# A change to a kernel

A Trainium2 kernel in Tile for eight cores. Each change is traced through the code before it is run; then its result is given, and at the end why.

## The inputs

From the reference program:

~~~python
D_MODEL = 1024
BATCH = 1
SEQ = 256
DEPTH = 2
EXPAND = 2
MIX_W = EXPAND * D_MODEL
A_W = MIX_W // 2
B_W = MIX_W - A_W
POOL_WINDOWS = (2, 4, 8, 16)
POOL_GROUPS = len(POOL_WINDOWS)
POOL_CH = A_W // POOL_GROUPS
CONV_K = 31
IN0_W = A_W + 2 * B_W + MIX_W
HEAD_DIM = 64
N_HEADS = D_MODEL // HEAD_DIM
ATT_W = N_HEADS * HEAD_DIM
IN1_W = 4 * ATT_W
MOBA_BLOCK = 256
MOBA_TOPK = 3
Q_CHUNK = 32
N_EVEN = (DEPTH + 1) // 2
N_ODD = DEPTH // 2
EPS = 1e-6
kernel_name = "hybrid_pool_conformer_moba_block"
_drawn_inputs = setup_float32
def setup_float32(seed: int = 0) -> dict:
    key = jax.random.key(0)
    ks = jax.random.split(key, 20)
    f32 = jnp.float32
    nrm = lambda k, shape, scale: jax.random.normal(k, shape, f32) * scale
    return {
        "x": nrm(ks[0], (BATCH, SEQ, D_MODEL), 1.0),
        "norm0_g": 1.0 + nrm(ks[1], (N_EVEN, D_MODEL), 0.05),
        "w_in0": nrm(ks[2], (N_EVEN, D_MODEL, IN0_W), D_MODEL ** -0.5),
        "pool_w": nrm(ks[3], (N_EVEN, POOL_GROUPS, POOL_CH, POOL_CH), POOL_CH ** -0.5),
        "pool_scale": 1.0 + nrm(ks[4], (N_EVEN, A_W), 0.1),
        "conv_w": nrm(ks[5], (N_EVEN, CONV_K, B_W), CONV_K ** -0.5),
        "conv_b": nrm(ks[6], (N_EVEN, B_W), 0.02),
        "cnorm_g": 1.0 + nrm(ks[7], (N_EVEN, B_W), 0.05),
        "cnorm_b": nrm(ks[8], (N_EVEN, B_W), 0.02),
        "w_out0": nrm(ks[9], (N_EVEN, MIX_W, D_MODEL), 0.5 * MIX_W ** -0.5),
        "norm1_g": 1.0 + nrm(ks[10], (N_ODD, D_MODEL), 0.05),
        "w_in1": nrm(ks[11], (N_ODD, D_MODEL, IN1_W), D_MODEL ** -0.5),
        "q_norm_g": 1.0 + nrm(ks[12], (N_ODD, HEAD_DIM), 0.05),
        "k_norm_g": 1.0 + nrm(ks[13], (N_ODD, HEAD_DIM), 0.05),
        "w_out1": nrm(ks[14], (N_ODD, ATT_W, D_MODEL), 0.5 * ATT_W ** -0.5),
    }
def setup_float32(seed=0):
    import zlib
    import numpy as np
    out = dict(_drawn_inputs(seed))
    spreads = {}
    factors = {'norm0_g': 3.293,
     'pool_scale': 3.115,
     'conv_b': 8.0,
     'cnorm_g': 7.703,
     'cnorm_b': 8.0,
     'norm1_g': 6.1,
     'q_norm_g': 8.0,
     'k_norm_g': 8.0}
    for name, (base, spread) in spreads.items():
        noise = np.random.default_rng([zlib.crc32(name.encode()), seed]).standard_normal(out[name].shape)
        drawn = base * np.exp(spread * noise) if base else spread * noise
        out[name] = __import__('jax').numpy.asarray(drawn.astype(out[name].dtype))
    for name, factor in factors.items():
        out[name] = (out[name] * factor).astype(out[name].dtype)
    return out
def setup_inputs():
    return {k: jnp.asarray(v).astype(jnp.bfloat16) for k, v in setup_float32(0).items()}
~~~

## The kernel

This version passes the check below.

~~~python
import numpy as np
import ml_dtypes
from concourse import mybir
import concourse.bass as bass
F16 = mybir.dt.float16
BF = mybir.dt.bfloat16
F32 = mybir.dt.float32
ALU = mybir.AluOpType
ACT = mybir.ActivationFunctionType
AX = mybir.AxisListType
CORES = ("core_a", "core_b", "hbm")
EPS = 1e-6
SC = 16.0
NEG = -1e30
def input_shard_spec():
    return {
        "pool_w": (None, ("core_a", "core_b"), None, "hbm"),
        "pool_scale": (None, CORES),
        "conv_w": (None, None, CORES),
        "conv_b": (None, CORES),
        "cnorm_g": (None, CORES),
        "cnorm_b": (None, CORES),
        "w_out0": (None, None, CORES),
        "norm1_g": (None, CORES),
        "w_out1": (None, None, CORES),
    }
def _constants():
    bf = ml_dtypes.bfloat16
    pool = np.zeros((4, 256, 256), np.float32)
    for g, w in enumerate((2, 4, 8, 16)):
        for t in range(256):
            lo = max(t + 1 - w, 0)
            pool[g, lo:t + 1, t] += 1.0 / (t + 1 - lo)
            pool[g, t, t] -= 1.0
    slopes = np.exp2(-8.0 * np.arange(1, 17, dtype=np.float32) / 16).astype(np.float32)
    ab = slopes[:, None] * np.arange(256, dtype=np.float32)[None, :]
    hi = ab.astype(bf)
    mid = (ab - hi.astype(np.float32)).astype(bf)
    lo_ = (ab - hi.astype(np.float32) - mid.astype(np.float32)).astype(bf)
    row = np.stack([hi, mid, lo_], 0).reshape(3, 8, 512).transpose(1, 0, 2).copy()
    return pool.astype(np.float16), row
def kernel(tc, ins, outs):
    nc = tc.nc
    out = outs[0]
    pool_np, row_np = _constants()
    pm_d = nc.inline_tensor(pool_np, name="cst_pm")
    row_d = nc.inline_tensor(row_np, name="cst_row")
    V, A, P, G, S = nc.vector, nc.scalar, nc.tensor, nc.gpsimd, nc.sync
    with tc.sbuf_pool(name="sb", bufs=1) as sb, tc.psum_pool(name="ps", bufs=7) as pp, \
            tc.psum_pool(name="pw", bufs=1) as pwp:
        def T(shape, dt, name):
            return sb.tile(shape, dt, name=name)
        def PS(shape, dt=F32):
            return pp.tile(shape, dt, name="psum", tag="psum")
        stall = T([128, 8, 4], F32, "stall")
        s1all = T([128, 8, 2], F32, "s1all")
        ya_all = [T([128, 8, 128], F16, f"ya_all{n}") for n in range(2)]
        yb_all = [T([128, 8, 128], F16, f"yb_all{n}") for n in range(2)]
        h1 = [T([128, 8, 128], F16, f"h1_{n}") for n in range(2)]
        y1all = [T([128, 8, 128], F16, f"y1all{n}") for n in range(2)]
        oall = [T([128, 8, 128], BF, f"oall{n}") for n in range(2)]
        bufs = [stall, s1all] + ya_all + yb_all + h1 + y1all + oall
        with tc.collective(replica_groups=[list(range(8))], shared_outs=[b[:] for b in bufs], sems=len(bufs)) as cc, \
                tc.manual_schedule():
            sems = list(cc.sems)
            def gather(dst, src, spread=False):
                r = sems.pop()
                if spread:
                    inc = cc.remote_dma_broadcast_einops(dst[:], src, remote_sem=r, repeat="R (a k) f -> S (R a) k f", sizes={"k": 8})
                else:
                    inc = cc.remote_dma_broadcast_einops(dst[:], src, remote_sem=r, repeat="R p f -> S p R f")
                cc.wait_inc(r, inc, acquire=[dst[:]])
            hs = [slice(0, 128), slice(128, 256)]
            c1 = [slice(0, 1), slice(1, 2)]
            xt = T([128, 2, 1024], BF, "xt")
            xr = ins["x"][0].rearrange("(n p) d -> p n d", p=128)
            S.dma_start(out=xt[:, :, 0:512], in_=xr[:, :, 0:512])
            pid = S.partition_id()
            rows_a = T([8, 128], BF, "rows_a")
            A.dma_start(out=rows_a[:], in_=ins["norm0_g"][0].rearrange("(k p) -> k p", p=128))
            A.dma_start(out=xt[:, :, 512:1024], in_=xr[:, :, 512:1024])
            rows_b = T([31, 128], BF, "rows_b")
            A.dma_start(out=rows_b[:], in_=ins["conv_w"][0])
            A.preload_act_table_set("silu_and_others")
            wrm = T([128, 256], BF, "wrm")
            V.memset(wrm[:], 0.0)
            pdum = pwp.tile([128, 256], F32, name="pdum")
            def warm(n):
                for _ in range(n):
                    P.matmul(pdum[:], lhsT=wrm[:, 0:128], rhs=wrm[:], start=True, stop=True, skip_group_check=True)
            idf = T([128, 128], F32, "idf")
            G.memset(idf[:], 1.0)
            G.affine_select(out=idf[:], in_=idf[:], pattern=[[-1, 128]], compare_op=ALU.is_equal, fill=0.0, base=0, channel_multiplier=1)
            idb = T([128, 128], BF, "idb")
            V.tensor_copy(idb[:], idf[:])
            zi = T([128, 164], F16, "zi")
            V.memset(zi[:], 0.0)
            idh = zi[:, 30:158]
            V.tensor_copy(idh, idf[:])
            id4 = T([128, 32], BF, "id4")
            for q in range(4):
                sl = slice(q * 32, q * 32 + 32)
                V.tensor_copy(id4[sl, :], idf[sl, sl])
            nhalf = T([128, 2], F32, "nhalf")
            V.memset(nhalf[:], -0.5)
            win = ins["w_in0"][0].rearrange("(k p) (c n) -> p k c n", p=128, c=5)
            wb = T([128, 8, 2, 128], BF, "wb")
            for lo in (0, 4):
                for c in (1, 0):
                    S.dma_start(out=wb[:, lo:lo + 4, c], in_=win[:, lo:lo + 4, 1 + c, bass.ds(pid * 128, 128)])
            wa = T([128, 8, 256], BF, "wa")
            for lo in (0, 4):
                S.dma_start(out=wa[:, lo:lo + 4], in_=win[:, lo:lo + 4, 0, bass.ds((pid // 2) * 256, 256)])
            wz = T([128, 2, 8, 128], BF, "wz")
            for j in (1, 0):
                for lo in (0, 4):
                    S.dma_start(out=wz[:, j, lo:lo + 4], in_=win[:, lo:lo + 4, 3 + j, bass.ds(pid * 128, 128)])
                if j == 1:
                    pw = T([128, 2, 128], BF, "pw")
                    S.dma_start(out=pw[:], in_=ins["pool_w"][0, 0].rearrange("(j p) e -> p j e", p=128))
                    pm = T([128, 2, 256], F16, "pm")
                    S.dma_start(out=pm[:], in_=pm_d[bass.ds(pid // 2, 1)].rearrange("o (j p) t -> p (o j) t", p=128))
            wo0 = T([128, 2, 8, 128], BF, "wo0")
            win1 = ins["w_in1"][0].rearrange("(k p) (c n) -> p k c n", p=128, c=4)
            w1 = T([128, 4, 8, 128], BF, "w1")
            wo1 = T([128, 8, 128], BF, "wo1")
            alr = T([3, 512], BF, "alr")
            def load_wo0(j):
                S.dma_start(out=wo0[:, j], in_=ins["w_out0"][0, j * 1024:(j + 1) * 1024].rearrange("(p k) d -> p k d", k=8))
            def load_w1(c, lo, gate=True):
                if gate:
                    V.memset(w1[0:1, c, lo, 0:1], 0.0)
                S.dma_start(out=w1[:, c, lo:lo + 4], in_=win1[:, lo:lo + 4, c, bass.ds(pid * 128, 128)])
            load_wo0(1)
            load_wo0(0)
            S.dma_start(out=alr[:], in_=row_d[bass.ds(pid, 1)].rearrange("o r k -> r (o k)"))
            rows_c = T([7, 128], BF, "rows_c")
            def small(j):
                if j < 5:
                    G.dma_start(out=rows_c[j:j + 1, :], in_=ins[["conv_b", "cnorm_g", "cnorm_b", "pool_scale", "norm1_g"][j]][:, :])
                else:
                    G.dma_start(out=rows_c[j:j + 1, :].rearrange("o (h d) -> o h d", h=2), in_=ins[["q_norm_g", "k_norm_g"][j - 5]][:, :].unsqueeze(1).to_broadcast([1, 2, 64]))
            for j in range(7):
                small(j)
            warm(11)
            pss = PS([128, 8], BF)
            P.transpose(pss[:], rows_a[:], idb[0:8, 0:8])
            g0 = T([128, 8], F32, "g0")
            V.tensor_scalar(out=g0[:], in0=pss[:], scalar1=1.0 / SC, scalar2=None, op0=ALU.mult)
            ssq = T([128, 2, 2], F32, "ssq")
            junk = T([128, 4, 512], BF, "junk")
            hT = T([128, 8, 256], F16, "hT")
            pst = []
            for d in range(2):
                pst.append(PS([128, 4, 256], BF))
                for k in range(4):
                    for n in range(2):
                        P.transpose(pst[d][:, k, hs[n]], xt[:, n, (d * 4 + k) * 128:(d * 4 + k + 1) * 128], idb[:])
                if d == 0:
                    warm(2)
                    psw = PS([128, 4, 8])
                    for b in range(4):
                        for q in range(4):
                            P.matmul(psw[32 * q:32 * q + 32, b], lhsT=rows_b[:, 32 * b:32 * b + 32], rhs=idb[0:31, q:q + 29:4], start=True, stop=True, skip_group_check=True)
                for n in range(2):
                    A.activation(junk[:, 2 * d + n], xt[:, n, d * 512:(d + 1) * 512], ACT.Square, scale=1.0 / 256, accum_out=ssq[:, d, n:n + 1])
                for k in range(4):
                    kx = d * 4 + k
                    V.tensor_scalar(out=hT[:, kx], in0=pst[d][:, k], scalar1=g0[:, kx:kx + 1], scalar2=None, op0=ALU.mult)
            ms = T([128, 2], F32, "ms")
            V.scalar_tensor_tensor(out=ms[:], in0=ssq[:, 0], scalar=4 * EPS / (SC * SC), in1=ssq[:, 1], op0=ALU.add, op1=ALU.add)
            r0h = T([128, 2], F32, "r0h")
            G.tensor_tensor(out=r0h[:], in0=ms[:], in1=nhalf[:], op=ALU.pow)
            pidg = G.partition_id()
            xc = T([128, 2, 128], BF, "xc")
            G.tensor_copy(xc[:], xt[:, :, bass.ds(pidg * 128, 128)])
            mkq = T([128, 4, 128], BF, "mkq")
            G.memset(mkq[:], 0.0)
            G.affine_select(out=mkq[:, 2:4], in_=mkq[:, 2:4], pattern=[[0, 2], [1, 128]], compare_op=ALU.is_ge, fill=NEG, base=0, channel_multiplier=-1)
            mqk = T([128, 2, 2, 128], BF, "mqk")
            G.memset(mqk[:], 0.0)
            G.affine_select(out=mqk[:, :, 1], in_=mqk[:, :, 1], pattern=[[0, 2], [-1, 128]], compare_op=ALU.is_ge, fill=NEG, base=0, channel_multiplier=1)
            w4 = T([128, 8, 4], BF, "w4")
            V.tensor_copy(w4[:].rearrange("p i b -> p b i"), psw[:])
            dg = T([128, 32, 32], BF, "dg")
            def diag(lo, hi):
                V.tensor_tensor(out=dg[:, lo:hi], in0=id4[:].unsqueeze(1).to_broadcast([128, hi - lo, 32]), in1=w4[:].rearrange("p i b -> p (i b)")[:, lo:hi].unsqueeze(2).to_broadcast([128, hi - lo, 32]), op=ALU.mult)
            pbb = [PS([128, 2, 128]) for n in range(2)]
            for k in range(4):
                for n in range(2):
                    P.matmul(pbb[n][:], lhsT=hT[:, k, hs[n]], rhs=wb[:, k], start=(k == 0), stop=False, skip_group_check=True)
            for c in (1, 0):
                for k in range(4, 8):
                    for n in range(2):
                        P.matmul(pbb[n][:, c], lhsT=hT[:, k, hs[n]], rhs=wb[:, k, c], start=False, stop=(k == 7), skip_group_check=True)
            pu = [PS([128, 284]) for b in range(4)]
            diag(0, 32)
            th = T([128, 2, 128], F32, "th")
            uT = T([128, 2, 128], F16, "uT")
            for n in range(2):
                A.activation(th[:, n], pbb[n][:, 1], ACT.Tanh, scale=r0h[:, c1[n]])
            for n in range(2):
                V.tensor_scalar(out=th[:, n], in0=th[:, n], scalar1=1.0, scalar2=r0h[:, c1[n]], op0=ALU.add, op1=ALU.mult)
                V.tensor_tensor(out=uT[:, n], in0=pbb[n][:, 0], in1=th[:, n], op=ALU.mult)
            psa = []
            def aproj(j, lo, hi):
                if lo == 0:
                    psa.append(PS([128, 256]))
                for k in range(lo, hi):
                    P.matmul(psa[j][:], lhsT=wa[:, k, j * 128:(j + 1) * 128], rhs=hT[:, k], start=(k == 0), stop=(k == 7))
            warm(3)
            u4 = T([128, 4, 284], F16, "u4")
            for b in range(4):
                for n in range(2):
                    for q in range(4):
                        sl = slice(q, 158) if n == 0 else slice(30, 156 + q)
                        lo = 0 if n == 0 else 158 - q
                        P.matmul(pu[b][32 * q:32 * q + 32, lo:lo + sl.stop - sl.start], lhsT=uT[:, n, 32 * b:32 * b + 32], rhs=zi[:, sl], start=True, stop=True, skip_group_check=True)
                if b % 2 == 0:
                    V.tensor_copy(u4[:, b], pu[b][:, 0:284])
                else:
                    A.copy(u4[:, b], pu[b][:, 0:284])
            psr = PS([128, 256])
            for n in range(2):
                P.matmul(psr[:, hs[n]], lhsT=r0h[:, c1[n]].to_broadcast([128, 128]), rhs=idf[:], start=True, stop=True)
            rb = T([128, 256], F32, "rb")
            psv = PS([128, 7], BF)
            P.transpose(psv[:], rows_c[:], idb[0:7, 0:7])
            vec = T([128, 7], F32, "vec")
            V.tensor_copy(vec[:], psv[:])
            aproj(0, 0, 4)
            pc = [PS([128, 128]) for n in range(2)]
            for n in range(2):
                for i in range(8):
                    for b in range(4):
                        P.matmul(pc[n][32 * b:32 * b + 32, :], lhsT=dg[:, 4 * i + b], rhs=u4[:, b, 4 * i + n * 128:4 * i + n * 128 + 128], start=(i == 0), stop=(i == 7), skip_group_check=True)
            c16 = T([128, 2, 128], F16, "c16")
            V.tensor_scalar(out=c16[:, 0], in0=pc[0][:], scalar1=vec[:, 0:1], scalar2=None, op0=ALU.add)
            A.activation(c16[:, 1], pc[1][:], ACT.Identity, bias=vec[:, 0:1])
            pcT = [PS([128, 128], F16) for n in range(2)]
            st = T([128, 2, 2], F32, "st")
            cj = T([128, 2, 128], BF, "cj")
            for n in range(2):
                P.transpose(pcT[n][:], c16[:, n], idh)
            aproj(0, 4, 8)
            for n in range(2):
                A.activation(cj[:, n], pcT[n][:], ACT.Square, accum_out=st[:, 1, c1[n]])
            for n in (1, 0):
                V.tensor_reduce(out=st[:, 0, c1[n]], in_=pcT[n][:], axis=AX.X, op=ALU.add)
            gather(stall, st[:].rearrange("p a b -> p (a b)"))
            V.tensor_scalar(out=rb[:], in0=psr[:], scalar1=2.0, scalar2=None, op0=ALU.mult)
            cng, cnb, psc, g1, qkg = (T([128, 1], F32, nm) for nm in ("cng", "cnb", "psc", "g1", "qkg"))
            V.tensor_scalar(out=cng[:], in0=vec[:, 1:2], scalar1=32.0, scalar2=None, op0=ALU.mult)
            V.tensor_copy(cnb[:], vec[:, 2:3])
            V.tensor_scalar(out=psc[:], in0=vec[:, 3:4], scalar1=2.0 / SC, scalar2=None, op0=ALU.mult)
            V.tensor_copy(g1[:], vec[:, 4:5])
            V.scalar_tensor_tensor(out=qkg[:], in0=vec[:, 5:6], scalar=0.125, in1=vec[:, 6:7], op0=ALU.mult, op1=ALU.mult)
            load_w1(0, 0)
            load_w1(0, 4)
            load_w1(1, 0)
            z = T([128, 2, 256], F32, "z")
            sz = T([128, 2, 256], F32, "sz")
            tot = T([128, 2, 2], F32, "tot")
            qv = T([128, 1, 2], F32, "qv")
            vv = T([128, 2], F32, "vv")
            mean = T([128, 2], F32, "mean")
            rs = T([128, 2], F32, "rs")
            ln = T([128, 2, 128], F16, "ln")
            yb = T([128, 2, 128], F32, "yb")
            y = T([128, 2, 256], F16, "y")
            a16 = T([128, 2, 256], F16, "a16")
            psz = {}
            def zproj(j):
                psz[j] = PS([128, 256])
                for k in range(8):
                    P.matmul(psz[j][:], lhsT=wz[:, j, k], rhs=hT[:, k], start=(k == 0), stop=(k == 7))
            def zact(j):
                V.tensor_tensor(out=z[:, j], in0=psz[j][:], in1=rb[:], op=ALU.mult)
                A.activation(sz[:, j], z[:, j], ACT.Silu)
            zproj(1)
            zact(1)
            A.copy(a16[:, 0], psa[0][:])
            V.tensor_reduce(out=tot[:].rearrange("p a b -> p (a b)"), in_=stall[:].rearrange("p r f -> p f r"), axis=AX.X, op=ALU.add)
            V.scalar_tensor_tensor(out=qv[:, 0], in0=tot[:, 0], scalar=-1.0 / 1024, in1=tot[:, 0], op0=ALU.mult, op1=ALU.mult)
            V.tensor_scalar(out=mean[:], in0=tot[:, 0], scalar1=1.0 / 1024, scalar2=None, op0=ALU.mult)
            V.tensor_tensor(out=vv[:], in0=qv[:, 0], in1=tot[:, 1], op=ALU.add)
            V.tensor_scalar(out=vv[:], in0=vv[:], scalar1=0.0, scalar2=1024 * EPS, op0=ALU.max, op1=ALU.add)
            G.tensor_tensor(out=rs[:], in0=vv[:], in1=nhalf[:], op=ALU.pow)
            aproj(1, 0, 8)
            A.copy(a16[:, 1], psa[1][:])
            zproj(0)
            zact(0)
            b16 = T([128, 2, 128], F16, "b16")
            psb = []
            for n in range(2):
                psb.append(PS([128, 128]))
                for j in range(2):
                    P.matmul(psb[n][:], lhsT=a16[:, j, hs[n]], rhs=pw[:, j], start=(j == 0), stop=(j == 1))
            for n in range(2):
                V.tensor_scalar(out=ln[:, n], in0=pcT[n][:], scalar1=mean[:, c1[n]], scalar2=rs[:, c1[n]], op0=ALU.subtract, op1=ALU.mult)
                pt = PS([128, 128], F16)
                P.transpose(pt[:], ln[:, n], idh)
                A.activation(yb[:, n], pt[:], ACT.Silu, scale=cng[:], bias=cnb[:])
            for n in range(2):
                V.scalar_tensor_tensor(out=y[:, 1, hs[n]], in0=yb[:, n], scalar=1.0 / SC, in1=sz[:, 1, hs[n]], op0=ALU.mult, op1=ALU.mult)
                gather(yb_all[n], y[:, 1, hs[n]], True)
            for n in range(2):
                V.tensor_scalar(out=b16[:, n], in0=psb[n][:], scalar1=r0h[:, c1[n]], scalar2=None, op0=ALU.mult)
            load_w1(1, 4)
            A.preload_act_table_set("natural_log_exp_and_others")
            psy = PS([128, 256])
            for n in range(2):
                P.matmul(psy[:], lhsT=b16[:, n], rhs=pm[:, n], start=(n == 0), stop=(n == 1))
            for n in range(2):
                V.scalar_tensor_tensor(out=y[:, 0, hs[n]], in0=psy[:, hs[n]], scalar=psc[:], in1=sz[:, 0, hs[n]], op0=ALU.mult, op1=ALU.mult)
                gather(ya_all[n], y[:, 0, hs[n]], True)
            load_w1(3, 0)
            load_w1(3, 4)
            idb16 = T([128, 128], BF, "idb16")
            V.tensor_scalar(out=idb16[:], in0=idf[:], scalar1=1.0 / SC, scalar2=None, op0=ALU.mult)
            onesf = T([128, 1], F32, "onesf")
            V.memset(onesf[:], 1.0)
            ones3 = T([3, 128], BF, "ones3")
            V.memset(ones3[:], 1.0)
            v16 = T([128, 2, 2, 65], F16, "v16")
            V.memset(v16[:, :, :, 64:65], 1.0)
            qT = T([128, 2, 2, 128], F16, "qT")
            V.memset(qT[:], 0.0)
            c40 = T([128, 2], F32, "c40")
            V.memset(c40[:, 0:1], 40.0)
            V.memset(c40[:, 1:2], -float(np.log(SC)))
            x1 = T([128, 256], F32, "x1")
            x1sq = T([128, 256], F32, "x1sq")
            h1c = T([128, 256], F16, "h1c")
            s1 = T([128, 2], F32, "s1")
            ps1 = []
            warm(4)
            for n in range(2):
                p = PS([128, 128])
                ps1.append(p)
                P.matmul(p[:], lhsT=xc[:, n], rhs=idb16[:], start=True, stop=False, skip_group_check=True)
                for k in range(8):
                    P.matmul(p[:], lhsT=wo0[:, 1, k], rhs=yb_all[n][:, k], start=False, stop=False, skip_group_check=True)
            warm(2)
            for n in range(2):
                p = ps1[n]
                for k in range(8):
                    P.matmul(p[:], lhsT=wo0[:, 0, k], rhs=ya_all[n][:, k], start=False, stop=(k == 7), skip_group_check=True)
                V.tensor_scalar(out=h1c[:, hs[n]], in0=p[:], scalar1=g1[:], scalar2=None, op0=ALU.mult)
                A.activation(x1sq[:, hs[n]], p[:], ACT.Square)
                gather(h1[n], h1c[:, hs[n]])
            ps2 = PS([128, 2])
            for n in range(2):
                P.matmul(ps2[:, c1[n]], lhsT=x1sq[:, hs[n]], rhs=onesf[:], start=True, stop=True)
            V.tensor_copy(s1[:], ps2[:])
            gather(s1all, s1[:])
            for c, lo in ((2, 0), (2, 4)):
                load_w1(c, lo)
            V.memset(wo1[0:1, 0, 0:1], 0.0)
            S.dma_start(out=wo1[:], in_=ins["w_out1"][0].rearrange("(p k) d -> p k d", k=8))
            for n in range(2):
                V.tensor_copy(x1[:, hs[n]], ps1[n][:])
            warm(12)
            t1 = T([128, 2], F32, "t1")
            et1 = T([128, 2], F32, "et1")
            lt = T([128, 2], F32, "lt")
            r1 = T([128, 2], F32, "r1")
            qsq = T([128, 2, 256], F32, "qsq")
            qm = T([128, 2, 4], F32, "qm")
            qr = T([128, 2, 4], F32, "qr")
            qk16 = T([128, 2, 2, 128], F16, "qk16")
            ex = T([128, 2, 128], F32, "ex")
            sz1 = T([128, 2, 128], F32, "sz1")
            kT = T([128, 256], F16, "kT")
            nm = T([128, 2, 2], BF, "nm")
            rl = T([128, 2, 2], F32, "rl")
            y1 = T([128, 2, 128], F16, "y1")
            y1T = T([128, 2, 128], F16, "y1T")
            o16 = T([128, 2, 128], BF, "o16")
            pT = [T([128, n + 1, 2, 128], F16, f"pT{n}") for n in range(2)]
            pq, pz, pv, pt, pS, pe, po, pf = ({} for _ in range(8))
            def row1():
                V.tensor_reduce(out=t1[:], in_=s1all[:].rearrange("p r f -> p f r"), axis=AX.X, op=ALU.add)
                V.tensor_scalar(out=t1[:], in0=t1[:], scalar1=1.0 / 1024, scalar2=EPS / (SC * SC), op0=ALU.mult, op1=ALU.add)
                V.tensor_scalar(out=et1[:], in0=t1[:], scalar1=EPS, scalar2=None, op0=ALU.mult)
                A.activation(lt[:], t1[:], ACT.Ln)
                A.activation(r1[:], lt[:], ACT.Exp, scale=-0.5)
            def qkproj(n):
                pq[n] = PS([128, 2, 128])
                for k in range(8):
                    P.matmul(pq[n][:], lhsT=h1[n][:, k], rhs=w1[:, 0:2, k], start=(k == 0), stop=(k == 7))
            def proj1(n, d, c):
                d[n] = PS([128, 128])
                for k in range(8):
                    P.matmul(d[n][:], lhsT=h1[n][:, k], rhs=w1[:, c, k], start=(k == 0), stop=(k == 7))
            def n_sq(n):
                A.activation(qsq[:, n], pq[n][:].rearrange("p a b -> p (a b)"), ACT.Square)
            def n_red(n):
                V.tensor_reduce(out=qm[:, n], in_=qsq[:, n].rearrange("p (a d) -> p a d", d=64), axis=AX.X, op=ALU.add)
            def n_ln(n):
                A.activation(qm[:, n], qm[:, n], ACT.Ln, scale=1.0 / 64, bias=et1[:, c1[n]])
            def n_exp(n):
                A.activation(qr[:, n], qm[:, n], ACT.Exp, scale=-0.5)
            def n_mul(n):
                V.tensor_tensor(
                    out=qk16[:, n].rearrange("p c (h d) -> p (c h) d", d=64),
                    in0=pq[n][:].rearrange("p c (h d) -> p (c h) d", d=64),
                    in1=qr[:, n].unsqueeze(2).to_broadcast([128, 4, 64]), op=ALU.mult)
            def qktr_pe(n):
                pt[n] = PS([128, 2, 128], F16)
                for a in range(2):
                    P.transpose(pt[n][:, a], qk16[:, n, a], idh)
            def qktr_ev(n):
                A.copy(kT[:, hs[n]], pt[n][:, 1])
                for h in range(2):
                    sl = slice(h * 64, h * 64 + 64)
                    V.tensor_scalar(out=qT[sl, n, h], in0=pt[n][sl, 0], scalar1=qkg[sl], scalar2=None, op0=ALU.mult)
            def s_pre(n):
                w = 128 * (n + 1)
                pS[n] = PS([128, 2, w])
                P.matmul(pS[n][:], lhsT=idb[:], rhs=mqk[:, :, 1 - n:2].rearrange("p h a b -> p h (a b)"), start=True, stop=False, skip_group_check=True)
                P.matmul(pS[n][:], lhsT=ones3[:], rhs=alr[:].rearrange("r (h k) -> r h k", h=2)[:, :, 0:w], start=False, stop=False, skip_group_check=True)
            def s_mm(n):
                for h in range(2):
                    P.matmul(pS[n][:, h], lhsT=qT[:, n, h], rhs=kT[:, 0:128 * (n + 1)], start=False, stop=(h == 1), skip_group_check=True)
            def s_max(n):
                V.tensor_reduce(out=nm[:, n], in_=pS[n][:], axis=AX.X, op=ALU.max, negate=True)
            def e_pre(n):
                pe[n] = PS([128, n + 1, 2, 128])
                P.matmul(pe[n][:].rearrange("p j h q -> p (j h) q"), lhsT=idb[:], rhs=mkq[:, 2 - 2 * n:4], start=True, stop=False, skip_group_check=True)
                for j in range(n + 1):
                    for h in range(2):
                        P.matmul(pe[n][:, j, h], lhsT=alr[:, h * 256 + j * 128:h * 256 + (j + 1) * 128], rhs=ones3[:], start=False, stop=False, skip_group_check=True)
            def e_mm(n):
                for j in range(n + 1):
                    P.matmul(pe[n][:, j], lhsT=kT[:, hs[j]], rhs=qT[:, n], start=False, stop=False, skip_group_check=True)
            def e_max(n):
                for j in range(n + 1):
                    for h in range(2):
                        P.matmul(pe[n][:, j, h], lhsT=nm[:, n, h:h + 1].to_broadcast([128, 128]), rhs=idb[:], start=False, stop=True, skip_group_check=True)
                A.activation(pT[n][:], pe[n][:], ACT.Exp)
            def vcopy(n):
                A.activation(v16[:, n, :, 0:64], pv[n][:].rearrange("p (h d) -> p h d", d=64), ACT.Copy, scale=r1[:, c1[n]])
            def zrelu(n):
                A.activation(ex[:, n], pz[n][:], ACT.Relu, scale=r1[:, c1[n]], bias=c40[:, 0:1])
            def zsig():
                A.activation(ex[:], ex[:], ACT.Exp, scale=-1.0, bias=c40[:, 0:1])
                A.activation(ex[:], ex[:], ACT.Ln, bias=1.0)
                A.activation(ex[:], ex[:], ACT.Exp, scale=-1.0, bias=c40[:, 1:2])
            def zmul(n):
                V.scalar_tensor_tensor(out=sz1[:, n], in0=pz[n][:], scalar=r1[:, c1[n]], in1=ex[:, n], op0=ALU.mult, op1=ALU.mult)
            def pvmm(n):
                po[n] = PS([128, 2, 65])
                for h in range(2):
                    for j in range(n + 1):
                        P.matmul(po[n][:, h], lhsT=pT[n][:, j, h], rhs=v16[:, j, h], start=(j == 0), stop=(j == n))
            def y1out(n):
                V.reciprocal(rl[:, n].unsqueeze(2), po[n][:, :, 64:65])
                for h in range(2):
                    V.scalar_tensor_tensor(out=y1[:, n, h * 64:(h + 1) * 64], in0=po[n][:, h, 0:64], scalar=rl[:, n, h:h + 1], in1=sz1[:, n, h * 64:(h + 1) * 64], op0=ALU.mult, op1=ALU.mult)
            def y1send(n):
                py = PS([128, 128], F16)
                P.transpose(py[:], y1[:, n], idh)
                V.tensor_copy(y1T[:, n], py[:])
                gather(y1all[n], y1T[:, n], True)
            def out_pre(n):
                pf[n] = PS([128, 128])
                P.matmul(pf[n][:], lhsT=x1[:, hs[n]], rhs=idf[:], start=True, stop=False)
            def outproj(n):
                for k in range(8):
                    P.matmul(pf[n][:], lhsT=y1all[n][:, k], rhs=wo1[:, k], start=False, stop=(k == 7))
                V.tensor_scalar(out=o16[:, n], in0=pf[n][:], scalar1=SC, scalar2=None, op0=ALU.mult)
                gather(oall[n], o16[:, n])
                S.dma_start(out=out[0, n * 128:(n + 1) * 128, :], in_=oall[n][:].rearrange("p r c -> p (r c)"))
            row1()
            qkproj(0)
            n_sq(0)
            n_red(0)
            qkproj(1)
            n_ln(0)
            n_sq(1)
            n_exp(0)
            n_red(1)
            n_mul(0)
            proj1(0, pz, 3)
            s_pre(0)
            e_pre(0)
            qktr_pe(0)
            proj1(1, pz, 3)
            n_ln(1)
            n_exp(1)
            n_mul(1)
            qktr_ev(0)
            qktr_pe(1)
            s_pre(1)
            s_mm(0)
            qktr_ev(1)
            e_mm(0)
            s_max(0)
            s_mm(1)
            zrelu(0)
            zrelu(1)
            s_max(1)
            e_max(0)
            proj1(0, pv, 2)
            vcopy(0)
            e_pre(1)
            e_mm(1)
            zsig()
            zmul(0)
            pvmm(0)
            y1out(0)
            e_max(1)
            proj1(1, pv, 2)
            vcopy(1)
            y1send(0)
            zmul(1)
            out_pre(0)
            out_pre(1)
            pvmm(1)
            y1out(1)
            y1send(1)
            warm(2)
            outproj(0)
            outproj(1)
~~~

## The check

Each version is built for the chip and then run in the instruction-level simulator with its race detector on. The run must end, and the outputs must be finite and agree with the reference within bounds. A version can fail by a data race, a semaphore race, a deadlock, NaN or inf, wrong values, a read of memory that it has not written, or a refusal by the build. The simulator fills memory that was never written with NaN and refuses most reads of bytes that still belong to an earlier tile. Tile gives a tile its slot at its first write; tiles of one tag take their slots in the order in which the code first writes them, while other ready work may be reordered; a deadlock over slots is found when the kernel is built.

## Change 1, to the kernel above

~~~diff
--- before.py
+++ after.py
@@ -103,6 +103,10 @@
                 V.tensor_copy(id4[sl, :], idf[sl, sl])
             nhalf = T([128, 2], F32, "nhalf")
             V.memset(nhalf[:], -0.5)
+            onesf = T([128, 1], F32, "onesf")
+            V.memset(onesf[:], 1.0)
+            ones3 = T([3, 128], BF, "ones3")
+            V.memset(ones3[:], 1.0)
             win = ins["w_in0"][0].rearrange("(k p) (c n) -> p k c n", p=128, c=5)
             wb = T([128, 8, 2, 128], BF, "wb")
             for lo in (0, 4):
@@ -134,14 +138,14 @@
             load_wo0(1)
             load_wo0(0)
             S.dma_start(out=alr[:], in_=row_d[bass.ds(pid, 1)].rearrange("o r k -> r (o k)"))
-            rows_c = T([7, 128], BF, "rows_c")
-            def small(j):
-                if j < 5:
-                    G.dma_start(out=rows_c[j:j + 1, :], in_=ins[["conv_b", "cnorm_g", "cnorm_b", "pool_scale", "norm1_g"][j]][:, :])
-                else:
-                    G.dma_start(out=rows_c[j:j + 1, :].rearrange("o (h d) -> o h d", h=2), in_=ins[["q_norm_g", "k_norm_g"][j - 5]][:, :].unsqueeze(1).to_broadcast([1, 2, 64]))
-            for j in range(7):
-                small(j)
+            load_w1(0, 0, False)
+            rows_d = T([1, 128], BF, "rows_d")
+            G.dma_start(out=rows_d[:], in_=ins["conv_b"][:, :])
+            rows_c = T([6, 128], BF, "rows_c")
+            for j, nm_ in enumerate(["cnorm_g", "cnorm_b", "pool_scale", "norm1_g"]):
+                G.dma_start(out=rows_c[j:j + 1, :], in_=ins[nm_][:, :])
+            for j, nm_ in enumerate(["q_norm_g", "k_norm_g"]):
+                G.dma_start(out=rows_c[4 + j:5 + j, :].rearrange("o (h d) -> o h d", h=2), in_=ins[nm_][:, :].unsqueeze(1).to_broadcast([1, 2, 64]))
             warm(11)
             pss = PS([128, 8], BF)
             P.transpose(pss[:], rows_a[:], idb[0:8, 0:8])
@@ -151,24 +155,29 @@
             junk = T([128, 4, 512], BF, "junk")
             hT = T([128, 8, 256], F16, "hT")
             pst = []
+            psw = None
+            def evict(k):
+                V.tensor_scalar(out=hT[:, k], in0=pst[k // 2][:, k % 2], scalar1=g0[:, k:k + 1], scalar2=None, op0=ALU.mult)
             for d in range(2):
-                pst.append(PS([128, 4, 256], BF))
-                for k in range(4):
+                for k in range(4 * d, 4 * d + 4):
+                    if k % 2 == 0:
+                        pst.append(PS([128, 2, 256], BF))
                     for n in range(2):
-                        P.transpose(pst[d][:, k, hs[n]], xt[:, n, (d * 4 + k) * 128:(d * 4 + k + 1) * 128], idb[:])
+                        P.transpose(pst[k // 2][:, k % 2, hs[n]], xt[:, n, k * 128:(k + 1) * 128], idb[:])
                 if d == 0:
-                    warm(2)
-                    psw = PS([128, 4, 8])
+                    psw = PS([128, 33])
                     for b in range(4):
                         for q in range(4):
-                            P.matmul(psw[32 * q:32 * q + 32, b], lhsT=rows_b[:, 32 * b:32 * b + 32], rhs=idb[0:31, q:q + 29:4], start=True, stop=True, skip_group_check=True)
+                            P.matmul(psw[32 * q:32 * q + 32, 8 * b:8 * b + 8], lhsT=rows_b[:, 32 * b:32 * b + 32], rhs=idb[0:31, q:q + 29:4], start=True, stop=True, skip_group_check=True)
                 for n in range(2):
                     A.activation(junk[:, 2 * d + n], xt[:, n, d * 512:(d + 1) * 512], ACT.Square, scale=1.0 / 256, accum_out=ssq[:, d, n:n + 1])
-                for k in range(4):
-                    kx = d * 4 + k
-                    V.tensor_scalar(out=hT[:, kx], in0=pst[d][:, k], scalar1=g0[:, kx:kx + 1], scalar2=None, op0=ALU.mult)
+            P.matmul(psw[:, 32:33], lhsT=rows_d[:], rhs=ones3[0:1, 0:1], start=True, stop=True, skip_group_check=True)
+            for k in range(6):
+                evict(k)
             ms = T([128, 2], F32, "ms")
             V.scalar_tensor_tensor(out=ms[:], in0=ssq[:, 0], scalar=4 * EPS / (SC * SC), in1=ssq[:, 1], op0=ALU.add, op1=ALU.add)
+            evict(6)
+            evict(7)
             r0h = T([128, 2], F32, "r0h")
             G.tensor_tensor(out=r0h[:], in0=ms[:], in1=nhalf[:], op=ALU.pow)
             pidg = G.partition_id()
@@ -181,7 +190,9 @@
             G.memset(mqk[:], 0.0)
             G.affine_select(out=mqk[:, :, 1], in_=mqk[:, :, 1], pattern=[[0, 2], [-1, 128]], compare_op=ALU.is_ge, fill=NEG, base=0, channel_multiplier=1)
             w4 = T([128, 8, 4], BF, "w4")
-            V.tensor_copy(w4[:].rearrange("p i b -> p b i"), psw[:])
+            cbias = T([128, 1], F32, "cbias")
+            V.tensor_copy(w4[:].rearrange("p i b -> p b i"), psw[:, 0:32].rearrange("p (b i) -> p b i", b=4))
+            V.tensor_copy(cbias[:], psw[:, 32:33])
             dg = T([128, 32, 32], BF, "dg")
             def diag(lo, hi):
                 V.tensor_tensor(out=dg[:, lo:hi], in0=id4[:].unsqueeze(1).to_broadcast([128, hi - lo, 32]), in1=w4[:].rearrange("p i b -> p (i b)")[:, lo:hi].unsqueeze(2).to_broadcast([128, hi - lo, 32]), op=ALU.mult)
@@ -197,67 +208,70 @@
             diag(0, 32)
             th = T([128, 2, 128], F32, "th")
             uT = T([128, 2, 128], F16, "uT")
+            zir = T([128, 2, 164], F16, "zir")
             for n in range(2):
                 A.activation(th[:, n], pbb[n][:, 1], ACT.Tanh, scale=r0h[:, c1[n]])
-            for n in range(2):
-                V.tensor_scalar(out=th[:, n], in0=th[:, n], scalar1=1.0, scalar2=r0h[:, c1[n]], op0=ALU.add, op1=ALU.mult)
-                V.tensor_tensor(out=uT[:, n], in0=pbb[n][:, 0], in1=th[:, n], op=ALU.mult)
+                V.tensor_scalar(out=zir[:, n], in0=zi[:], scalar1=r0h[:, c1[n]], scalar2=None, op0=ALU.mult)
+            for n in range(2):
+                V.scalar_tensor_tensor(out=uT[:, n], in0=th[:, n], scalar=1.0, in1=pbb[n][:, 0], op0=ALU.add, op1=ALU.mult)
             psa = []
             def aproj(j, lo, hi):
                 if lo == 0:
                     psa.append(PS([128, 256]))
                 for k in range(lo, hi):
                     P.matmul(psa[j][:], lhsT=wa[:, k, j * 128:(j + 1) * 128], rhs=hT[:, k], start=(k == 0), stop=(k == 7))
-            warm(3)
+            aproj(0, 0, 4)
+            warm(1)
             u4 = T([128, 4, 284], F16, "u4")
             for b in range(4):
                 for n in range(2):
                     for q in range(4):
                         sl = slice(q, 158) if n == 0 else slice(30, 156 + q)
                         lo = 0 if n == 0 else 158 - q
-                        P.matmul(pu[b][32 * q:32 * q + 32, lo:lo + sl.stop - sl.start], lhsT=uT[:, n, 32 * b:32 * b + 32], rhs=zi[:, sl], start=True, stop=True, skip_group_check=True)
+                        P.matmul(pu[b][32 * q:32 * q + 32, lo:lo + sl.stop - sl.start], lhsT=uT[:, n, 32 * b:32 * b + 32], rhs=zir[:, n, sl], start=True, stop=True, skip_group_check=True)
                 if b % 2 == 0:
                     V.tensor_copy(u4[:, b], pu[b][:, 0:284])
                 else:
                     A.copy(u4[:, b], pu[b][:, 0:284])
-            psr = PS([128, 256])
-            for n in range(2):
-                P.matmul(psr[:, hs[n]], lhsT=r0h[:, c1[n]].to_broadcast([128, 128]), rhs=idf[:], start=True, stop=True)
-            rb = T([128, 256], F32, "rb")
-            psv = PS([128, 7], BF)
-            P.transpose(psv[:], rows_c[:], idb[0:7, 0:7])
-            vec = T([128, 7], F32, "vec")
-            V.tensor_copy(vec[:], psv[:])
-            aproj(0, 0, 4)
+            aproj(0, 4, 8)
             pc = [PS([128, 128]) for n in range(2)]
             for n in range(2):
                 for i in range(8):
                     for b in range(4):
                         P.matmul(pc[n][32 * b:32 * b + 32, :], lhsT=dg[:, 4 * i + b], rhs=u4[:, b, 4 * i + n * 128:4 * i + n * 128 + 128], start=(i == 0), stop=(i == 7), skip_group_check=True)
             c16 = T([128, 2, 128], F16, "c16")
-            V.tensor_scalar(out=c16[:, 0], in0=pc[0][:], scalar1=vec[:, 0:1], scalar2=None, op0=ALU.add)
-            A.activation(c16[:, 1], pc[1][:], ACT.Identity, bias=vec[:, 0:1])
+            V.tensor_scalar(out=c16[:, 0], in0=pc[0][:], scalar1=cbias[:], scalar2=None, op0=ALU.add)
+            A.activation(c16[:, 1], pc[1][:], ACT.Identity, bias=cbias[:])
+            idb16 = T([128, 128], BF, "idb16")
+            V.tensor_scalar(out=idb16[:], in0=idf[:], scalar1=1.0 / SC, scalar2=None, op0=ALU.mult)
             pcT = [PS([128, 128], F16) for n in range(2)]
             st = T([128, 2, 2], F32, "st")
             cj = T([128, 2, 128], BF, "cj")
             for n in range(2):
                 P.transpose(pcT[n][:], c16[:, n], idh)
-            aproj(0, 4, 8)
-            for n in range(2):
-                A.activation(cj[:, n], pcT[n][:], ACT.Square, accum_out=st[:, 1, c1[n]])
-            for n in (1, 0):
-                V.tensor_reduce(out=st[:, 0, c1[n]], in_=pcT[n][:], axis=AX.X, op=ALU.add)
+            A.activation(cj[:, 0], pcT[0][:], ACT.Square, accum_out=st[:, 1, 0:1])
+            V.tensor_reduce(out=st[:, 0, 1:2], in_=pcT[1][:], axis=AX.X, op=ALU.add)
+            V.tensor_reduce(out=st[:, 0, 0:1], in_=pcT[0][:], axis=AX.X, op=ALU.add)
+            A.activation(cj[:, 1], pcT[1][:], ACT.Square, accum_out=st[:, 1, 1:2])
             gather(stall, st[:].rearrange("p a b -> p (a b)"))
+            load_w1(0, 4)
+            load_w1(1, 0)
+            load_w1(1, 4)
+            psr = PS([128, 256])
+            for n in range(2):
+                P.matmul(psr[:, hs[n]], lhsT=r0h[:, c1[n]].to_broadcast([128, 128]), rhs=idf[:], start=True, stop=True)
+            rb = T([128, 256], F32, "rb")
+            psv = PS([128, 6], BF)
+            P.transpose(psv[:], rows_c[:], idb[0:6, 0:6])
+            vec = T([128, 6], F32, "vec")
+            V.tensor_copy(vec[:], psv[:])
             V.tensor_scalar(out=rb[:], in0=psr[:], scalar1=2.0, scalar2=None, op0=ALU.mult)
             cng, cnb, psc, g1, qkg = (T([128, 1], F32, nm) for nm in ("cng", "cnb", "psc", "g1", "qkg"))
-            V.tensor_scalar(out=cng[:], in0=vec[:, 1:2], scalar1=32.0, scalar2=None, op0=ALU.mult)
-            V.tensor_copy(cnb[:], vec[:, 2:3])
-            V.tensor_scalar(out=psc[:], in0=vec[:, 3:4], scalar1=2.0 / SC, scalar2=None, op0=ALU.mult)
-            V.tensor_copy(g1[:], vec[:, 4:5])
-            V.scalar_tensor_tensor(out=qkg[:], in0=vec[:, 5:6], scalar=0.125, in1=vec[:, 6:7], op0=ALU.mult, op1=ALU.mult)
-            load_w1(0, 0)
-            load_w1(0, 4)
-            load_w1(1, 0)
+            V.tensor_scalar(out=cng[:], in0=vec[:, 0:1], scalar1=32.0, scalar2=None, op0=ALU.mult)
+            V.tensor_copy(cnb[:], vec[:, 1:2])
+            V.tensor_scalar(out=psc[:], in0=vec[:, 2:3], scalar1=2.0 / SC, scalar2=None, op0=ALU.mult)
+            V.tensor_copy(g1[:], vec[:, 3:4])
+            V.scalar_tensor_tensor(out=qkg[:], in0=vec[:, 4:5], scalar=0.125, in1=vec[:, 5:6], op0=ALU.mult, op1=ALU.mult)
             z = T([128, 2, 256], F32, "z")
             sz = T([128, 2, 256], F32, "sz")
             tot = T([128, 2, 2], F32, "tot")
@@ -288,12 +302,10 @@
             G.tensor_tensor(out=rs[:], in0=vv[:], in1=nhalf[:], op=ALU.pow)
             aproj(1, 0, 8)
             A.copy(a16[:, 1], psa[1][:])
+            b16 = T([128, 2, 128], F16, "b16")
+            psb = [PS([128, 128]) for n in range(2)]
             zproj(0)
-            zact(0)
-            b16 = T([128, 2, 128], F16, "b16")
-            psb = []
-            for n in range(2):
-                psb.append(PS([128, 128]))
+            for n in range(2):
                 for j in range(2):
                     P.matmul(psb[n][:], lhsT=a16[:, j, hs[n]], rhs=pw[:, j], start=(j == 0), stop=(j == 1))
             for n in range(2):
@@ -301,12 +313,14 @@
                 pt = PS([128, 128], F16)
                 P.transpose(pt[:], ln[:, n], idh)
                 A.activation(yb[:, n], pt[:], ACT.Silu, scale=cng[:], bias=cnb[:])
-            for n in range(2):
-                V.scalar_tensor_tensor(out=y[:, 1, hs[n]], in0=yb[:, n], scalar=1.0 / SC, in1=sz[:, 1, hs[n]], op0=ALU.mult, op1=ALU.mult)
-                gather(yb_all[n], y[:, 1, hs[n]], True)
-            for n in range(2):
-                V.tensor_scalar(out=b16[:, n], in0=psb[n][:], scalar1=r0h[:, c1[n]], scalar2=None, op0=ALU.mult)
-            load_w1(1, 4)
+            V.tensor_tensor(out=z[:, 0], in0=psz[0][:], in1=rb[:], op=ALU.mult)
+            V.tensor_scalar(out=b16[:, 0], in0=psb[0][:], scalar1=r0h[:, c1[0]], scalar2=None, op0=ALU.mult)
+            V.scalar_tensor_tensor(out=y[:, 1, hs[0]], in0=yb[:, 0], scalar=1.0 / SC, in1=sz[:, 1, hs[0]], op0=ALU.mult, op1=ALU.mult)
+            gather(yb_all[0], y[:, 1, hs[0]], True)
+            A.activation(sz[:, 0], z[:, 0], ACT.Silu)
+            V.tensor_scalar(out=b16[:, 1], in0=psb[1][:], scalar1=r0h[:, c1[1]], scalar2=None, op0=ALU.mult)
+            V.scalar_tensor_tensor(out=y[:, 1, hs[1]], in0=yb[:, 1], scalar=1.0 / SC, in1=sz[:, 1, hs[1]], op0=ALU.mult, op1=ALU.mult)
+            gather(yb_all[1], y[:, 1, hs[1]], True)
             A.preload_act_table_set("natural_log_exp_and_others")
             psy = PS([128, 256])
             for n in range(2):
@@ -316,12 +330,6 @@
                 gather(ya_all[n], y[:, 0, hs[n]], True)
             load_w1(3, 0)
             load_w1(3, 4)
-            idb16 = T([128, 128], BF, "idb16")
-            V.tensor_scalar(out=idb16[:], in0=idf[:], scalar1=1.0 / SC, scalar2=None, op0=ALU.mult)
-            onesf = T([128, 1], F32, "onesf")
-            V.memset(onesf[:], 1.0)
-            ones3 = T([3, 128], BF, "ones3")
-            V.memset(ones3[:], 1.0)
             v16 = T([128, 2, 2, 65], F16, "v16")
             V.memset(v16[:, :, :, 64:65], 1.0)
             qT = T([128, 2, 2, 128], F16, "qT")
@@ -349,6 +357,7 @@
                 V.tensor_scalar(out=h1c[:, hs[n]], in0=p[:], scalar1=g1[:], scalar2=None, op0=ALU.mult)
                 A.activation(x1sq[:, hs[n]], p[:], ACT.Square)
                 gather(h1[n], h1c[:, hs[n]])
+                V.tensor_copy(x1[:, hs[n]], ps1[n][:])
             ps2 = PS([128, 2])
             for n in range(2):
                 P.matmul(ps2[:, c1[n]], lhsT=x1sq[:, hs[n]], rhs=onesf[:], start=True, stop=True)
@@ -358,9 +367,6 @@
                 load_w1(c, lo)
             V.memset(wo1[0:1, 0, 0:1], 0.0)
             S.dma_start(out=wo1[:], in_=ins["w_out1"][0].rearrange("(p k) d -> p k d", k=8))
-            for n in range(2):
-                V.tensor_copy(x1[:, hs[n]], ps1[n][:])
-            warm(12)
             t1 = T([128, 2], F32, "t1")
             et1 = T([128, 2], F32, "et1")
             lt = T([128, 2], F32, "lt")
@@ -378,6 +384,7 @@
             y1T = T([128, 2, 128], F16, "y1T")
             o16 = T([128, 2, 128], BF, "o16")
             pT = [T([128, n + 1, 2, 128], F16, f"pT{n}") for n in range(2)]
+            pvt, ptt = [], []
             pq, pz, pv, pt, pS, pe, po, pf = ({} for _ in range(8))
             def row1():
                 V.tensor_reduce(out=t1[:], in_=s1all[:].rearrange("p r f -> p f r"), axis=AX.X, op=ALU.add)
@@ -390,9 +397,14 @@
                 for k in range(8):
                     P.matmul(pq[n][:], lhsT=h1[n][:, k], rhs=w1[:, 0:2, k], start=(k == 0), stop=(k == 7))
             def proj1(n, d, c):
-                d[n] = PS([128, 128])
+                if d is pz:
+                    d[n] = pdum[:, hs[n]]
+                else:
+                    if n == 0:
+                        pvt.append(PS([128, 2, 128]))
+                    d[n] = pvt[0][:, n]
                 for k in range(8):
-                    P.matmul(d[n][:], lhsT=h1[n][:, k], rhs=w1[:, c, k], start=(k == 0), stop=(k == 7))
+                    P.matmul(d[n], lhsT=h1[n][:, k], rhs=w1[:, c, k], start=(k == 0), stop=(k == 7), skip_group_check=True)
             def n_sq(n):
                 A.activation(qsq[:, n], pq[n][:].rearrange("p a b -> p (a b)"), ACT.Square)
             def n_red(n):
@@ -407,11 +419,14 @@
                     in0=pq[n][:].rearrange("p c (h d) -> p (c h) d", d=64),
                     in1=qr[:, n].unsqueeze(2).to_broadcast([128, 4, 64]), op=ALU.mult)
             def qktr_pe(n):
-                pt[n] = PS([128, 2, 128], F16)
+                if n == 0:
+                    ptt.append(PS([128, 2, 2, 128], F16))
+                pt[n] = ptt[0][:, n]
                 for a in range(2):
                     P.transpose(pt[n][:, a], qk16[:, n, a], idh)
-            def qktr_ev(n):
+            def qktr_kev(n):
                 A.copy(kT[:, hs[n]], pt[n][:, 1])
+            def qktr_qev(n):
                 for h in range(2):
                     sl = slice(h * 64, h * 64 + 64)
                     V.tensor_scalar(out=qT[sl, n, h], in0=pt[n][sl, 0], scalar1=qkg[sl], scalar2=None, op0=ALU.mult)
@@ -440,15 +455,17 @@
                         P.matmul(pe[n][:, j, h], lhsT=nm[:, n, h:h + 1].to_broadcast([128, 128]), rhs=idb[:], start=False, stop=True, skip_group_check=True)
                 A.activation(pT[n][:], pe[n][:], ACT.Exp)
             def vcopy(n):
-                A.activation(v16[:, n, :, 0:64], pv[n][:].rearrange("p (h d) -> p h d", d=64), ACT.Copy, scale=r1[:, c1[n]])
+                A.activation(v16[:, n, :, 0:64], pv[n].rearrange("p (h d) -> p h d", d=64), ACT.Copy, scale=r1[:, c1[n]])
             def zrelu(n):
-                A.activation(ex[:, n], pz[n][:], ACT.Relu, scale=r1[:, c1[n]], bias=c40[:, 0:1])
-            def zsig():
+                A.activation(ex[:, n], pz[n], ACT.Relu, scale=r1[:, c1[n]], bias=c40[:, 0:1])
+            def zsig1():
                 A.activation(ex[:], ex[:], ACT.Exp, scale=-1.0, bias=c40[:, 0:1])
+            def zsig2():
                 A.activation(ex[:], ex[:], ACT.Ln, bias=1.0)
+            def zsig3():
                 A.activation(ex[:], ex[:], ACT.Exp, scale=-1.0, bias=c40[:, 1:2])
             def zmul(n):
-                V.scalar_tensor_tensor(out=sz1[:, n], in0=pz[n][:], scalar=r1[:, c1[n]], in1=ex[:, n], op0=ALU.mult, op1=ALU.mult)
+                V.scalar_tensor_tensor(out=sz1[:, n], in0=pz[n], scalar=r1[:, c1[n]], in1=ex[:, n], op0=ALU.mult, op1=ALU.mult)
             def pvmm(n):
                 po[n] = PS([128, 2, 65])
                 for h in range(2):
@@ -472,6 +489,10 @@
                 V.tensor_scalar(out=o16[:, n], in0=pf[n][:], scalar1=SC, scalar2=None, op0=ALU.mult)
                 gather(oall[n], o16[:, n])
                 S.dma_start(out=out[0, n * 128:(n + 1) * 128, :], in_=oall[n][:].rearrange("p r c -> p (r c)"))
+            s_pre(0)
+            s_pre(1)
+            e_pre(0)
+            e_pre(1)
             row1()
             qkproj(0)
             n_sq(0)
@@ -483,36 +504,36 @@
             n_red(1)
             n_mul(0)
             proj1(0, pz, 3)
-            s_pre(0)
-            e_pre(0)
+            zrelu(0)
+            proj1(1, pz, 3)
             qktr_pe(0)
-            proj1(1, pz, 3)
             n_ln(1)
+            qktr_kev(0)
             n_exp(1)
             n_mul(1)
-            qktr_ev(0)
+            proj1(0, pv, 2)
             qktr_pe(1)
-            s_pre(1)
+            zrelu(1)
+            qktr_qev(0)
+            qktr_kev(1)
             s_mm(0)
-            qktr_ev(1)
+            qktr_qev(1)
             e_mm(0)
             s_max(0)
             s_mm(1)
-            zrelu(0)
-            zrelu(1)
+            e_mm(1)
+            proj1(1, pv, 2)
+            zsig1()
+            zsig2()
             s_max(1)
             e_max(0)
-            proj1(0, pv, 2)
             vcopy(0)
-            e_pre(1)
-            e_mm(1)
-            zsig()
+            zsig3()
+            pvmm(0)
             zmul(0)
-            pvmm(0)
             y1out(0)
+            vcopy(1)
             e_max(1)
-            proj1(1, pv, 2)
-            vcopy(1)
             y1send(0)
             zmul(1)
             out_pre(0)
@@ -520,6 +541,5 @@
             pvmm(1)
             y1out(1)
             y1send(1)
-            warm(2)
             outproj(0)
             outproj(1)
~~~

### Trace

1. Hunks in order.
 - `onesf` and `ones3` move up beside `nhalf`.
 - `load_w1(0, 0, False)` is issued early. `conv_b` goes to a new `rows_d`, and `rows_c` shrinks to 6 rows.
 - `pst` becomes four [128, 2, 256] tiles, `psw` becomes [128, 33], and `evict` calls go around `ms`.
 - `cbias` comes from `psw[:, 32:33]`. `zir` carries `r0h`, so `uT` loses it.
 - `aproj(0, ...)`, `psr`, `psv`, `idb16`, three gated `w1` loads and the `st` statistics move.
 - `zact(0)` is opened up among the `yb` gathers, and the `x1` copies move up.
 - `pz` goes into `pdum`, `pv` shares `pvt`, and `pt` shares `ptt`.
 - `qktr_ev` and `zsig` are split. The tail is reordered, and `warm(12)` and the last `warm(2)` go.

2. First writers of the moved constants. `rhs=ones3[0:1, 0:1]` in the `psw` matmul follows `V.memset(ones3[:], 1.0)`. `idb16` is written after `c16` and before the `xc` matmuls, from `idf`. `onesf` is written long before `ps2`. Each has its writer first.

3. Does the bias column survive or damage the taps? The taps fill `8 * b:8 * b + 8`, so b=0 gives 0:8, b=1 gives 8:16 and b=3 gives 24:32. The last matmul has `lhsT=rows_d[:]` ([1, 128]) and a [1, 1] moving operand, so it writes `conv_b[m]` into column 32. Its `start=True` clears bits over the bank but not data (the Trainium skill, PSUM page), and the taps are already complete. The copy splits 0:32 as `(b i)` with b=4, the same mapping as the old [4, 8]. Both operands are bf16 starting at partition 0, and the 132 bytes fit one bank.

4. Row indices. `rows_c` is now 0 cnorm_g, 1 cnorm_b, 2 pool_scale, 3 norm1_g, 4 q, 5 k. `cng` reads 0:1, `cnb` 1:2, `psc` 2:3, `g1` 3:4 and `qkg` 4:5 with 5:6. The transpose uses `idb[0:6, 0:6]` with output [128, 6]. The old index 0 is served by `cbias`. All agree.

5. The `pst` split. k=0 appends tile 0, k=2 tile 1, k=4 tile 2 and k=6 tile 3. `evict(0)` reads `pst[0][:, 0]`, `evict(5)` reads `pst[2][:, 1]` and `evict(7)` reads `pst[3][:, 1]`. All eight `hT` slices are written before the `pbb` matmuls need them. `ms` sits between evictions and needs only ScalarE sums.

6. Is the scale kept? Before, uT = pbb0·(th+1)·r0h. Now uT = pbb0·(th+1), and the moving operand is `zir[:, n, sl]`, that is `zi` times `r0h` per token. The contraction runs over tokens, so token t's identity row brings r0h[t]. With mean square near 1, `ms` is about 1024/65536 = 1/64 and r0h about 8, well inside fp16. `zi` is written over all 164 columns, and the last slice, 30:159, stays inside. The fused VectorE operation has only one PSUM input, `pbb[n][:, 0]`.

7. PSUM slots in the first half, seven of them. The first writes are pss, pst0, pst1, psw, pst2, pst3 and pbb0, which makes seven. pbb1 takes a freed one, since `g0` has read pss. psa0 and pu0 to pu3 follow: pbb0, pbb1, psa0 and four pu make seven, with pst and psw read out earlier. pc0 and pc1 come after the `u4` copies and the `uT` reads. Then psa0, two pcT, psr, psv and psz1 make six. Later, two pcT, psz0, two psb and two `pt` make seven, because psa1 and psz1 have earlier readers. No PE write depends on a read placed behind it.

8. PSUM slots in the tail. ps1 is read by `h1c`, `x1sq` and the moved `x1` copies, all before `s_pre(0)`. `s1` frees ps2. The holds are pS0, pS1, pe0 and pe1 (4), pq0 and pq1 (6), then ptt (7). pvt is the eighth and comes at `proj1(0, pv, 2)`, after `n_mul(0)`, the last reader of pq0. Is there a cycle? `n_mul(0)` needs `n_exp(0)` and `qkproj(0)`, both earlier, so no. po0 takes pq1's slot after `n_mul(1)`. By then the final `qktr_qev(1)` also precedes it, so ptt is free as well. py, pf0, pf1 and po1 follow the last reads of pS, pe and pvt in the code. The slot deadlock is closed.

9. Shared banks. `pz` halves are `pdum[:, 0:128]` and `pdum[:, 128:256]`. Can a `warm` overwrite them before `zmul(1)`? The last surviving call is `warm(2)` before the ya matmuls, and `warm(12)` and the later `warm(2)` are removed. Would `proj1(1, pz, 3)` with `start=True` spoil half 0? That group has reached k=7, and only bits are cleared. The same holds for pvt: group 0 completes before group 1 opens. In ptt the n=1 transposes write aligned fp16 pairs in the second 512 bytes, leaving n=0 data for the later `qktr_qev(0)`. The PE writes and ACT or DVE reads share a tile, so Tile's same-bank tracking orders them.

10. Early masks. `s_pre` and `e_pre` cover their whole tiles with a starting matmul, each in its own bank; the largest is 2·256·4 = 2048 bytes. Unrelated starts hit other banks. `s_mm`, `e_mm` and `e_max` then add. `e_mm(1)` follows `qktr_kev(1)` and `qktr_qev(1)`, and `e_max(1)` follows `s_max(1)`.

11. ACT chain. Both `zrelu` calls precede `zsig1`, and `zsig2`, `zsig3` and `zmul` follow in order. `vcopy(0)` precedes `pvmm(0)`, and `vcopy(1)` precedes `pvmm(1)`. `sz[:, 0]` is written before `y[:, 0]`, and `z[:, 0]` after `rb`. The last Silu precedes the exp/ln preload.

12. Gathers and loads. Their order is stall, yb 0/1, ya 0/1, h1 0/1, s1all, y1all 0/1, oall 0/1: twelve pops from twelve semaphores, in the same sequence on every core. All eight `w1` pieces are still loaded: (0,0), (0,4), (1,0), (1,4), (3,0), (3,4), (2,0), (2,4). The ungated one has no earlier user of its bytes. Removing the gate removes only a delay.

13. Weighing. No step found a fault. The riskiest new access is `pz` living in `pdum`, closed by there being no `warm` after `proj1(0, pz, 3)`. The eighth tail slot is next, closed by `n_mul(0)` standing before pvt's first write. The forecast is that the version ends with correct values.

Verdict before the run: it passes the check (chance of passing: 85 in 100).

### Result

The version passed the check.

## Why change 1 passed

A near version read memory that it had not written, or went out of bounds:

~~~text
concourse.bass_interp.WorkerFailure: Worker process crashed during simulation: 1 (exit code 1), 2 (exit code 1), 3 (exit code 1), 4 (exit code 1), 5 (exit code 1), 6 (exit code 1), 7 (exit code 1), 8 (exit code 1)
Worker 1 raised RuntimeError: Attempt to read data for psum tensor psum_214 (id: 5) accessed memory that's uninitialized
(The other workers' errors are in this exception's `raised`, and on stderr.)
~~~

From that version to this one:

~~~diff
--- before.py
+++ after.py
@@ -172,4 +172,5 @@
                 for n in range(2):
                     A.activation(junk[:, 2 * d + n], xt[:, n, d * 512:(d + 1) * 512], ACT.Square, scale=1.0 / 256, accum_out=ssq[:, d, n:n + 1])
+            P.matmul(psw[:, 32:33], lhsT=rows_d[:], rhs=ones3[0:1, 0:1], start=True, stop=True, skip_group_check=True)
             for k in range(6):
                 evict(k)
@@ -200,5 +201,4 @@
                 for n in range(2):
                     P.matmul(pbb[n][:], lhsT=hT[:, k, hs[n]], rhs=wb[:, k], start=(k == 0), stop=False, skip_group_check=True)
-            P.matmul(psw[:, 32:33], lhsT=rows_d[:], rhs=ones3[0:1, 0:1], start=True, stop=True, skip_group_check=True)
             for c in (1, 0):
                 for k in range(4, 8):
~~~

The riskiest place is the bias column. `psw` now has 33 columns, and `V.tensor_copy(cbias[:], psw[:, 32:33])` reads the last one. Only one instruction writes it: `P.matmul(psw[:, 32:33], lhsT=rows_d[:], rhs=ones3[0:1, 0:1], ...)`. In this version that matmul is written before the `evict` loop, hence before both the `w4` and the `cbias` copies, so the copy depends on it as an ordinary read after write.

The near version wrote the same matmul after the first `pbb` loop, below `V.tensor_copy(cbias[:], psw[:, 32:33])`. Tile takes dependencies in the order the code is written, so there the copy came before its producer and column 32 held nothing. The simulator stopped with "Attempt to read data for psum tensor psum_214 (id: 5) accessed memory that's uninitialized"; the message does not name `psw`, but the moved matmul is the only difference, and column 32 of `psw` is the only PSUM data it writes.

The rule that decides, that a read needs its writer earlier in the code, comes from the code's order and the message. The other new sharings hold too: the `pz` halves in `pdum` meet no later `warm`, and `pvt` is first written after `n_mul(0)`, the last reader of `pq[0]`.

On a chip. No chip run of this version is shown, and a pass in the simulator leaves that open.

The trace in hindsight. Step 3 decided it, although it checks the column's contents and layout and leaves the matmul's place before the `cbias` copy unstated; the printed order supports it. Step 13 ranked `pz` in `pdum` as the riskiest access, and the near run shows the bias column was the nearer danger.

Step 8 holds by the order of the code: `pvmm(0)` comes after `qktr_qev(1)`, and py is first written in `y1send(0)`, after `e_max(1)` and `vcopy(1)`, so py, pf0, pf1 and po1 do come in the code after the last reads of pS, pe and pvt.

The pass settles the doubts over slots and over the shared banks in the simulator.

To carry over. When a matmul that fills one column of a shared PSUM tile is added or moved, check that it is written in the code above the copy that reads that column, not merely above the result's later use.
